# A change to a kernel

A Trainium2 kernel in raw Bass. Each change is traced through the code before it is run; then its result is given, and at the end why.

## The inputs

From the reference program:

~~~python
D_MODEL = 1024
BATCH = 1
SEQ = 256
DEPTH = 1
CHUNK = 64
D_MIX = D_MODEL
ATTN_HEADS = 8
ATTN_KV_HEADS = 2
HEAD_DIM = 64
ATTN_GROUP = ATTN_HEADS // ATTN_KV_HEADS
WINDOW = 128
WIN_CHUNKS = WINDOW // CHUNK
BAND = (WIN_CHUNKS + 1) * CHUNK
D_ATTN = ATTN_HEADS * HEAD_DIM
D_KV = ATTN_KV_HEADS * HEAD_DIM
POOL_WINDOWS = (2, 4, 8, 16)
POOL_GROUPS = len(POOL_WINDOWS)
D_POOL = D_MIX - D_ATTN
POOL_GROUP_DIM = D_POOL // POOL_GROUPS
D_IN = D_ATTN + 2 * D_KV + D_POOL
REL_BUCKETS = 32
REL_MAX_DIST = 128
PEER_KEYS = 128
PEER_EXPERTS = PEER_KEYS * PEER_KEYS
PEER_HEADS = 8
PEER_TOPK = 16
PEER_QDIM = 256
PEER_HALF = PEER_QDIM // 2
PEER_TOKEN_BLOCK = 128
EPS = 1e-6
NEG_INF = -1e30
N_HEADS = 8
HEAD_DIM_2 = D_MODEL // N_HEADS
ATTN_WIDTH = N_HEADS * HEAD_DIM_2
ROT_DIM = HEAD_DIM_2 // 4
ROPE_THETA = 500000.0
MOBA_BLOCK = 256
MOBA_TOPK = 3
Q_CHUNK = 32
LRU_WIDTH = D_MODEL
LRU_BLOCKS = 4
LRU_BLOCK_WIDTH = LRU_WIDTH // LRU_BLOCKS
CONV_WIDTH = 4
LRU_C = 8.0
def setup_inputs(seed=0):
    out = dict(first_inputs(seed))
    for name, value in second_inputs(seed + 1).items():
        if name != "x":
            out[name + "_2"] = value
    return out
def setup_inputs(seed=0):
    import zlib
    import numpy as np
    out = dict(_drawn_inputs(seed))
    spreads = {}
    factors = {'norm1_g': 3.441,
     'q_norm_g': 8.0,
     'k_norm_g': 8.0,
     'attn_sinks': 8.0,
     'pool_scale': 11.863,
     'norm2_g': 56.696,
     'b_rg_a_2': 64.0,
     'b_rg_i_2': 64.0,
     'rel_bias': 3.382,
     'attn_pre_norm_2': 6.232,
     'attn_post_norm_2': 32.027,
     'conv_b_2': 43.223,
     'mlp_pre_norm_2': 28.8,
     'mlp_post_norm_2': 33.855}
    for name, (base, spread) in spreads.items():
        noise = np.random.default_rng([zlib.crc32(name.encode()), seed]).standard_normal(out[name].shape)
        drawn = base * np.exp(spread * noise) if base else spread * noise
        out[name] = jnp.asarray(drawn.astype(out[name].dtype))
    for name, factor in factors.items():
        out[name] = (out[name] * factor).astype(out[name].dtype)
    return out
~~~

## The kernel

This version passes the check below. Parts that the changes do not touch are left out, as marked.

~~~python
import math
from contextlib import ExitStack
import numpy as np
import concourse.bass as bass
from concourse import mybir
F32 = mybir.dt.float32
F32R = mybir.dt.float32r
U32 = mybir.dt.uint32
ALU = mybir.AluOpType
ACT = mybir.ActivationFunctionType
AX = mybir.AxisListType.X
P = 128
SEQ = 256
NT = SEQ // P
D = 1024
NC_ = D // P
EPS = 1e-6
NEG = -1e30
FLT_LOW = -3.0e38
HEADS = 8
KV = 2
HD = 64
QK_COLS = (HEADS + KV) * HD
CHUNK = 64
REL_LO = -(P + P - 1)
REL_N = 384
POOL_WINDOWS = (2, 4, 8, 16)
PH = 8
TOPK = 16
NKEYS = 128
SLOTS = NT * TOPK
TOPK_STAGES = 16
ROT = 32
HD2 = 128
RING = 4
SPLIT = 4
# ... lines 37 to 43 stand in the diff
SPLIT_LATE = W_PQ + QUERIES_FIRST + 2
PRIOR = {13: 5, 14: 6, 15: 7, 16: 4, 17: 9, 18: 8, 19: 9, 20: 12, 21: 13, 22: 14, 23: 15, 24: 16}
OWN_HOME = (8, 9, 10, 11, 12, 114, 115)
W_BA, W_BL, W_OUT2, W_MLP, W_END = 90, 98, 106, 114, 178
F_P, F_PQ, F_X2, F_QK2, F_RG, F_G2, F_GATES = 0, 2, 18, 26, 42, 58, 66
F_BA, F_BL, F_UP = 82, 90, 98
C_N1, C_PS, C_AP, C_CW, C_CB, C_BA, C_BI, C_LAM, C_MP, C_QG, C_END = 0, 8, 12, 20, 52, 60, 68, 76, 84, 92, 94
def bc(ap, axis, n):
    a = ap.unsqueeze(axis)
    shape = list(a.shape)
    shape[axis] = n
    return a.broadcast_to(shape)
def topk_at(h, t):
    return (t if h == 0 else h + 1) * TOPK_STAGES
def xn_at(k, t, half=1):
    if k == 0:
        return t + 1
    if k == 2:
        return 7 if t == 0 else 8 + half
    return (2 if k == 1 else 9) + 2 * t + half + 1
def p_at(b, t, hh=0):
    return 4 + t if b else 1 if t == 0 else 2 + hh
HALVES = [slice(0, 512), slice(512, 1024)]
PARTS = [(2, 1), (3, 0), (3, 1), (4, 0), (4, 1), (5, 0), (5, 1)]
def part_at(r, t):
    return 2 * PARTS.index((r, t))
def norm_at(r, t):
    return 6 + 2 * t + (r - 3) if r in (3, 4) else 2 * r + t
def build(nc, A, out):
    ctx = ExitStack()
    with ctx:
        def sb(name, shape, dt=F32):
            return ctx.enter_context(nc.sbuf_tensor(name, shape, dt))
        def sem(name):
            return ctx.enter_context(nc.semaphore(name))
        ps = ctx.enter_context(nc.psum_tensor("ps", [P, 8, 512], F32))
        def banks(b, n=1):
            return ps[:, b:b + n, :].rearrange("p b n -> p (b n)")
# ... lines 82 to 100 left out
        ident = sb("ident", [P, P])
# ... lines 102 to 104 left out
        iota16 = sb("iota16", [P, TOPK])
# ... lines 106 to 110 left out
        root_spare = sb("root_spare", [P, 1])
        eps_col = sb("eps_col", [P, 1])
# ... lines 113 to 141 left out
        uv_ring = view(arena, 0, GRING, 2 * D)
# ... lines 143 to 149 left out
        sc_all = view(arena2, 0, PH, 4 * NKEYS)
        subk = view(arena2, 4096, 2 * PH, NKEYS)
# ... lines 152 to 170 left out
        cand2 = view(bias_flat, 1536, NT, 256)
        diag = view(prob, 0, GRING, P)
        eq = view(prob, 1024, 4, TOPK, TOPK)
        vals = sb("vals", [P, NT, 2, TOPK])
        ixu = sb("ixu", [P, 4, TOPK], U32)
        ixf = sb("ixf", [P, 4, TOPK])
        best = sb("best", [P, NT, TOPK])
        posu = sb("posu", [P, NT, TOPK], U32)
        poshl = sb("poshl", [P, NT, 2, TOPK], U32)
        posf = sb("posf", [P, NT, 2, TOPK])
        dec = sb("dec", [P, NT, 2, TOPK])
        idx_all = sb("idx_all", [P, PH, SLOTS], U32)
        nbest = sb("nbest", [P, NT])
        ex = sb("ex", [P, 2, NT, TOPK])
        exs = sb("exs", [P, 2, NT])
        exr = sb("exr", [P, 2, NT])
        gates = sb("gates", [P, 2, SLOTS])
        acts = sb("acts", [P, 2 * SLOTS])
        gel = sb("gel", [P, 2 * SLOTS])
        wts = sb("wts", [P, 2 * SLOTS])
        rel_dram = nc.dram_tensor("rel_scratch", (HEADS, REL_N), F32).ap()
        x_ld = [sem(f"x_ld{t}") for t in range(NT)]
        cols_ld, sinks_ld, pool_ld, row_ld, cst_ld, subk_ld = map(
            sem, ("cols_ld", "sinks_ld", "pool_ld", "row_ld", "cst_ld", "subk_ld"))
        rel_st, bias_ld, out_st = map(sem, ("rel_st", "bias_ld", "out_st"))
        w_ready = [sem(f"w_ready{i}") for i in range(RING)]
        w_used, w_hi, w_lo, rgw_ld = map(sem, ("w_used", "w_hi", "w_lo", "rgw_ld"))
        const_ready = sem("const_ready")
        spare_set = sem("spare_set")
        sq_done, root_done, inv_done = map(sem, ("sq_done", "root_done", "inv_done"))
        part_sq, gained_done, first_half_done = map(sem, ("part_sq", "gained_done", "first_half_done"))
        xn_done, tr_done, xT_act, xT_dve = map(sem, ("xn_done", "tr_done", "xT_act", "xT_dve"))
        rel_mm, rel_cp = sem("rel_mm"), sem("rel_cp")
        qksq_done, v1_done, qkms, qkroot, qkinv_s, qn_done = map(
            sem, ("qksq_done", "v1_done", "qkms", "qkroot", "qkinv_s", "qn_done"))
        rg_done, proj_evac, gated_evac = map(sem, ("rg_done", "proj_evac", "gated_evac"))
        qkT_done, qkT_evac = sem("qkT_done"), sem("qkT_evac")
        pool_mm, q_pool_done, band_mm, pool_evac, pool_lo = map(
            sem, ("pool_mm", "q_pool_done", "band_mm", "pool_evac", "pool_lo"))
        q0_mm, q0_rows, q0_turned, q0_evac = map(sem, ("q0_mm", "q0_rows", "q0_turned", "q0_evac"))
        sc0_done, sc0_evac, half_sq = map(sem, ("sc0_done", "sc0_evac", "half_sq"))
        s_done, s_evac, mx_step, negm_done, exp_done, den_step, p_done = map(
            sem, ("s_done", "s_evac", "mx_step", "negm_done", "exp_done", "den_step", "p_done"))
        pT_done, pT_evac, pv_done, aT_done, aT_lo = map(
            sem, ("pT_done", "pT_evac", "pv_done", "aT_done", "aT_lo"))
        mix_added = sem("mix_added")
        spx, spa = sem("spx"), sem("spa")
        sc_done, sc_evac = sem("sc_done"), sem("sc_evac")
        tk, half_decoded = sem("tk"), sem("half_decoded")
        ex_done, gates_done = sem("ex_done"), sem("gates_done")
        uv_ready = [sem(f"uv_ready{i}") for i in range(GRING)]
        dots_done, gel_done, w_done, diag_made, v_used = map(
            sem, ("dots_done", "gel_done", "w_done", "diag_made", "v_used"))
        x2_done = sem("x2_done")
        v2_act, v2_dve = sem("v2_act"), sem("v2_dve")
        swap_ld = [sem(f"swap_ld{n}") for n in range(2)]
        rope_step, rope_done, g_evac = map(sem, ("rope_step", "rope_done", "g_evac"))
        conv_step, a_done, th_done, lru_step, sqrt_done, hl_done, hid_sq = map(
            sem, ("conv_step", "a_done", "th_done", "lru_step", "sqrt_done", "hl_done", "hid_sq"))
        hl_hi, hl_lo = sem("hl_hi"), sem("hl_lo")
        gt_step, merged_done, sums_done = sem("gt_step"), sem("merged_done"), sem("sums_done")
        post_step, hid_done = map(sem, ("post_step", "hid_done"))
# ... lines 233 to 240 left out
        def split_pair(n):
            if n in (W_P + 2, W_P + 3):
                return pq_hl[:, n - W_P - 2]
            if n in (W_PQ, W_PQ + 1):
                return pq_hl[:, n - W_PQ]
            if n in (W_OUT, W_OUT + 1):
                return late_hl[:, n - W_OUT]
            if n in (W_OUT + 2, W_PQ + 2) or n >= W_MLP and (n - W_MLP) % 16 == 0:
# ... lines 249 to 258 left out
        def turn_cols(n, count):
            at = n % (2 * SLOTS)
            return slice(at, at + count)
        def uv_slot(n):
            return uv_ring[:, uv_at[n % GRING], :]
# ... lines 264 to 266 left out
        passed = {nc.gpsimd.engine: sem("passed_pool"), nc.vector.engine: sem("passed_dve")}
        block = ctx.enter_context(nc.Block())
        @block.sync
        def _(sp_):
            for t in range(NT):
                sp_.dma_start(x[:, t, :], A["x"][:, t, :]).then_inc(x_ld[t], 16)
            for n in range(RING):
                sp_.dma_start(ring[:, n, :], A["weights"][n]).then_inc(w_ready[n], 16)
            def next_weight(n):
                sp_.wait_ge(w_lo, n - RING + 1)
                sp_.dma_start(ring[:, n % RING, :], A["weights"][n]).then_inc(w_ready[n % RING], 16)
# ... lines 278 to 290 left out
            last = PH * SLOTS - 1
            sp_.wait_ge(uv_ready[last % GRING], 16 * (last // GRING + 1))
            with sp_.Fori(0, (W_END - W_X2) // RING) as j:
                for s in range(RING):
                    n = W_X2 + s
                    sp_.wait_ge(w_lo, j * RING + (n - RING + 1))
                    sp_.dma_start(ring[:, n % RING, :], A["weights"][j * RING + n]).then_inc(w_ready[n % RING], 16)
        @block.gpsimd
        def _(pool):
            pool.memset(ident[:], 0.0).then_inc(const_ready, 1)
            pool.memset(causal[:], 0.0).then_inc(const_ready, 1)
            pool.memset(root_spare[:], 0.0).then_inc(spare_set, 1)
            pool.memset(eps_col[:], EPS).then_inc(spare_set, 1)
            pool.iota(iota16[:], [[1, TOPK]], base=0, channel_multiplier=0,
                      allow_small_or_imprecise_dtypes=True).then_inc(const_ready, 1)
            pool.wait_ge(const_ready, 3)
            pool.affine_select(out=ident[:], in_=ident[:], compare_op=ALU.not_equal, fill=1.0, base=0,
# ... lines 308 to 310 left out
            def split_lo(n, i=None, step=8):
                if i is None:
                    pool.wait_ge(w_hi, n + 1)
                else:
                    hold(pool, w_hi, i * step + (n + 1))
                pair = split_pair(n)
                pool.tensor_tensor(pair[:, 1], raw(n), pair[:, 0].bitcast(F32), ALU.subtract).then_inc(w_lo, 1)
            for n in range(W_PQ + QUERIES_FIRST):
                split_lo(n)
            def gather(h, c):
                n = h * SLOTS + c
                if n >= GRING:
                    pool.wait_ge(v_used, n - GRING + 1)
                pool.indirect_dma_start(uv_slot(n), None, A["peer_uv"],
                                        bass.IndirectOffsetOnAxis(idx_all[:, h, c:c + 1], 0))\
                    .then_inc(uv_ready[n % GRING], 16)
            for h in range(PH):
                for c in range(SLOTS):
                    if h == 0 and c == 0:
                        pool.wait_ge(band_mm, 2)
                        pool.wait_ge(half_decoded, 9)
                    elif h == 0 and c == TOPK:
                        pool.wait_ge(half_decoded, 18)
                    elif h == 0 and c % (TOPK // 2) == 0:
                        pool.wait_ge(tk, topk_at(0, c // TOPK) + TOPK_STAGES)
                    elif c == 0:
                        pool.wait_ge(tk, topk_at(h, 0) + TOPK_STAGES)
                    if h == 0 and c == 1:
                        pool.wait_ge(pv_done, 4)
                    if h == 0 and c == 4:
                        pool.wait_ge(w_used, W_OUT + 2)
# ... lines 342 to 350 stand in the diff
                split_lo(n)
            with pool.Fori(0, (W_MLP - W_X2) // 8 - 1) as i:
                for n in range(W_X2 + 8, W_X2 + 16):
                    split_lo(n, i)
            with pool.Fori(0, (W_END - W_MLP) // 16) as i:
                for n in range(W_MLP, W_MLP + 16):
                    split_lo(n, i, 16)
        @block.scalar
        def _(act):
            act.dma_start(cols[:], A["cols"]).then_inc(cols_ld, 16)
            act.dma_start(onehot[:], A["onehot"]).then_inc(cst_ld, 16)
            act.dma_start(rel_sb[:], A["rel_bias"]).then_inc(cst_ld, 16)
            def square_sum(t, src):
                act.activation(xn[:, t, :], src, ACT.Square, accum_out=ssq[:, t:t + 1]).then_inc(sq_done, 1)
            def load_table(func):
                act.activation(root_spare[:], root_spare[:], func)
            def load_root_table():
                load_table(ACT.Sqrt)
            def square_root(r, t):
                act.wait_ge(sq_done, norm_at(r, t) + 1)
                eps = eps_col[:]
                if r == 1:
                    act.wait_ge(half_sq, 2 * t + 2)
                    eps = half_eps[:, t:t + 1]
                if (r, t) in PARTS:
                    act.wait_ge(part_sq, part_at(r, t) + 2)
                    eps = part_eps[:, t:t + 1]
                act.activation(root[:, t:t + 1], ssq[:, t:t + 1], ACT.Sqrt, bias=eps,
                               scale=1.0 / D).then_inc(root_done, 1)
            def first_half_square(r, t, src):
                act.activation(xn[:, t, 0:512], src, ACT.Square, accum_out=part_ssq[:, t:t + 1]).then_inc(part_sq, 1)
                act.wait_ge(part_sq, part_at(r, t) + 1)
                act.activation(part_eps[:, t:t + 1], part_ssq[:, t:t + 1], ACT.Identity, bias=eps_col[:],
                               scale=1.0 / D).then_inc(part_sq, 1)
            def second_half_square(t, src):
                act.activation(xn[:, t, 512:D], src, ACT.Square, accum_out=ssq[:, t:t + 1]).then_inc(sq_done, 1)
            def split_hi(n, i=None, step=8):
                def at(value, scale):
                    return value if i is None else i * scale + value
                act.wait_ge(w_ready[n % RING], at(16 * (n // RING + 1), step // RING * 16))
                if n >= SPLIT and n not in OWN_HOME:
                    act.wait_ge(w_used, at(PRIOR.get(n, n - SPLIT) + 1, step))
                act.activation(split_pair(n)[:, 0], raw(n), ACT.Identity).then_inc(w_hi, 1)
            def evac_xT(k, t, gain, chunks=range(NC_)):
                for c in chunks:
# ... lines 396 to 410 left out
            split_hi(0)
            square_root(0, 1)
            evac_xT(0, 0, C_N1)
            split_hi(1)
            evac_xT(0, 1, C_N1)
            for n in range(2, W_P):
                split_hi(n)
# ... lines 418 to 420 left out
            for n in range(W_P, W_P + 3):
                split_hi(n)
# ... lines 423 to 430 left out
            split_hi(W_P + 3)
            act.wait_ge(qkms, 1)
            act.activation(qk_root[:], qk_ss[:], ACT.Sqrt, bias=eps_col[:], scale=1.0 / HD).then_inc(qkroot, 1)
            act.wait_ge(spx, 2)
            act.activation(sp[:, 1, :], sp[:, 0, :], ACT.Exp).then_inc(spa, 1)
# ... lines 436 to 445 left out
            split_hi(W_OUT)
            pool_features(1)
            split_hi(W_OUT + 1)
# ... lines 449 to 451 left out
            split_hi(W_OUT + 2)
            split_hi(W_OUT + 3)
# ... lines 454 to 456 left out
            def exponentials(b, t, midway=None):
                act.wait_ge(negm_done, 2 * b + t + 1)
                for h in range(HEADS):
# ... lines 460 to 462 left out
                    i = act.activation(to, prob_view(t)[:, h, :], ACT.Exp,
                                       bias=negm[:, t, h:h + 1], accum_out=den[:, t, h:h + 1])
                if b == 0:
                    i = act.activation(esink(t), sinkm[:, t, :], ACT.Exp)
# ... lines 467 to 490 left out
            split_hi(W_OUT + 4)
# ... lines 492 to 494 left out
            split_hi(W_OUT + 5)
            for kv in range(KV):
                heads_out(0, kv)
            for n in range(W_OUT + 6, W_PQ + QUERIES_FIRST):
                split_hi(n)
            exponentials(0, 1)
            load_root_table()
            def mix_square(t):
# ... lines 503 to 506 left out
                act.activation(half_eps[:, t:t + 1], half_ssq[:, t:t + 1], ACT.Identity, bias=eps_col[:],
# ... lines 508 to 515 left out
            def query(m):
                act.wait_ge(w_used, W_PQ + m + 1)
                act.activation(qpT[:, m // 2 % 2, m % 2, :], banks((F_PQ + m) % 2)[:, 0:SEQ],
                               ACT.Identity).then_inc(proj_evac, 1)
            def first_queries(t):
                if t == 0:
                    act.wait_ge(q0_mm, 1)
                else:
                    act.wait_ge(w_used, W_PQ + 2)
# ... lines 525 to 533 left out
            def gate_exps(h, tiles=range(NT)):
# ... lines 535 to 537 left out
                for t in tiles:
                    act.activation(ex[:, h % 2, t, :], best[:, t, :], ACT.Exp, bias=nbest[:, t:t + 1],
                                   accum_out=exs[:, h % 2, t:t + 1]).then_inc(ex_done, 1)
            def x2_square(t):
                if t == 0:
                    act.wait_ge(v_used, PH * SLOTS - TOPK)
                    act.activation(xn[:, 0, :], banks(2, 2), ACT.Square, accum_out=ssq[:, 0:1]).then_inc(sq_done, 1)
                else:
                    act.wait_ge(first_half_done, 1)
                    first_half_square(2, 1, banks(4))
                    act.wait_ge(v_used, PH * SLOTS)
                    second_half_square(1, banks(5))
            def weights(n, count, turn):
                act.wait_ge(dots_done, n + count)
                act.activation(gel[:, turn_cols(n, count)], acts[:, turn_cols(n, count)], ACT.Gelu).then_inc(gel_done, 1)
                act.wait_ge(w_done, turn)
                for m in range(n, n + count):
                    if m >= GRING:
                        act.wait_ge(v_used, m - GRING + 1)
                    act.activation(diag[:, m % GRING, :], ident[:], ACT.Identity,
                                   scale=wts[:, turn_cols(m, 1)]).then_inc(diag_made, 1)
            def pair_weights(h, p):
                n = h * SLOTS + 2 * p
                if n == PH * SLOTS - 2:
                    weights(n, 1, n // 2 + 1)
                    weights(n + 1, 1, n // 2 + 2)
                else:
                    weights(n, 2, n // 2 + 1)
            first_queries(0)
            evac_probT(0, range(2, 4))
            act.wait_ge(band_mm, 2)
            evac_probT(0, range(4, 6))
# ... lines 570 to 593 stand in the diff
                        query(QUERIES_FIRST + 1)
                    if h == 0 and p == 6:
                        scores_out(1)
                        gate_exps(0, range(1, 2))
                    late, step = divmod(h * SLOTS + 2 * p - LATE_FROM, SLOTS_PER_QUERY)
                    m = QUERIES_FIRST + 2 + late
                    if late >= 0 and step == 0 and m < 2 * PH - AHEAD:
                        split_hi(W_PQ + m + AHEAD)
                    if late >= 0 and step == SLOTS_PER_QUERY - 2 and m <= 2 * PH:
                        if m < 2 * PH:
                            query(m)
                        if late and m % 2 == 0:
                            scores_out(m // 2 - 1)
                    if h < PH - 1 and p == 11:
                        gate_exps(h + 1)
                    if h == PH - 1 and p == 0:
                        act.wait_ge(tk, topk_at(PH - 1, 0) + TOPK_STAGES)
                        act.dma_start(rope_cos, A["rope_cos"]).then_inc(cst_ld, 16)
                        act.dma_start(rope_sin, A["rope_sin"]).then_inc(cst_ld, 16)
                    if h == PH - 1 and p == 10:
                        x2_square(0)
                        square_root(2, 0)
                    if h == PH - 1 and p in (13, 14):
                        evac_xT(2, 0, C_AP, range(4 * (p - 13), 4 * (p - 12)))
            load_root_table()
            x2_square(1)
            square_root(2, 1)
            split_hi(W_X2)
            evac_xT(2, 1, C_AP)
            act.dma_start(rg_w, A["rg_weights"]).then_inc(rgw_ld, 16)
            for n in range(W_X2 + 1, W_X2 + AHEAD):
                split_hi(n)
            act.dma_start(row_gain[:], A["attn_post"].broadcast_to([P, D])).then_inc(row_ld, 16)
            for m in range(8):
                split_hi(W_X2 + m + AHEAD)
# ... lines 629 to 640 left out
            for m in range(16):
                split_hi(W_QK2 + m + AHEAD)
                if m == 8:
                    swap_rows(0)
                if m == 15:
                    load_table(ACT.Sigmoid)
# ... lines 647 to 656 left out
            split_hi(W_G2 + AHEAD)
            act.wait_ge(proj_evac, F_RG + 16)
            act.wait_ge(rope_done, 1)
            for c in range(8):
                act.activation(a_buf[:, c, :], Rg[:, c, :], ACT.Exp, scale=s8[:, c:c + 1]).then_inc(a_done, 1)
                if c % 4 == 3:
                    split_hi(W_G2 + AHEAD + 1 + c // 4)
            for c in range(8):
                act.wait_ge(a_done, c + 1)
                act.activation(Rg[:, c, :], Rg[:, c, :], ACT.Tanh, scale=s8n[:, c:c + 1]).then_inc(th_done, 1)
                if c % 4 == 3:
                    split_hi(W_G2 + AHEAD + 3 + c // 4)
            for n in range(W_G2 + AHEAD + 5, W_V2 + AHEAD):
                split_hi(n)
            for t in range(NT):
                exponentials(1, t)
                split_hi(W_V2 + AHEAD + t)
            for n in range(W_V2 + AHEAD + 2, W_V2 + AHEAD + 5):
                split_hi(n)
            act.wait_ge(g_evac, 8)
            act.activation(projT[:, 24:32, :], projT[:, 24:32, :], ACT.Gelu_apprx_tanh).then_inc(proj_evac, 8)
            for n in range(W_V2 + AHEAD + 5, W_GATES + AHEAD):
                split_hi(n)
            load_table(ACT.Sigmoid)
            act.wait_ge(w_used, W_V2 + 8)
            act.copy(v2[:, 0, :], banks(4, 2)).then_inc(v2_act, 1)
            def gate_evacs(first):
                for m in range(first, first + 8):
                    split_hi(W_GATES + m + AHEAD)
# ... lines 686 to 697 left out
            split_hi(W_BA + AHEAD)
            act.wait_ge(hl_done, 1)
            act.wait_ge(w_used, W_GATES + 16)
            for m in range(8):
                act.activation(xT[:, 0, m, :], xc[:, m, :], ACT.Identity).then_inc(hl_hi, 1)
                split_hi(W_BA + AHEAD + 1 + m)
            for n in range(W_BA + AHEAD + 9, W_MLP + 2):
                split_hi(n)
# ... lines 706 to 732 left out
            split_hi(W_MLP + 2)
            def mlp_turn(i):
                for m in range(16):
                    if not isinstance(i, int):
                        split_hi(W_MLP + m + AHEAD, i, 16)
                    elif W_MLP + 16 * i + m + AHEAD < W_END:
                        split_hi(W_MLP + 16 * i + m + AHEAD)
# ... lines 740 to 755 left out
        def _(dve):
# ... lines 757 to 772 left out
            def split_lo(pair, c, src):
                return dve.tensor_tensor(pair[:, 1, c, :], src, pair[:, 0, c, :].bitcast(F32), ALU.subtract)
# ... lines 775 to 801 left out
            def softplus():
                count = [2]
                def chain(i):
                    count[0] += 1
                    i.then_inc(spx, 1)
                    dve.wait_ge(spx, count[0])
# ... lines 808 to 930 left out
            def decode(h, stage, tiles, ks):
# ... lines 932 to 934 left out
                if stage == 0:
                    dve.tensor_scalar(poshl[:, ts, 0, ks], posu[:, ts, ks], 4, None, ALU.logical_shift_right)
                    return dve.tensor_scalar(poshl[:, ts, 1, ks], posu[:, ts, ks], TOPK - 1, None, ALU.bitwise_and)
                if stage == 1:
                    return dve.tensor_copy(posf[:, ts, :, ks], poshl[:, ts, :, ks])
                if stage == 2:
                    return dve.tensor_tensor(eq[:, rs, ks, :],
                                             bc(posf[:, ts].rearrange("p t h k -> p (t h) k")[:, :, ks], 3, TOPK),
                                             bc(bc(iota16[:], 1, n), 1, 2 * len(tiles)), ALU.is_equal)
                if stage == 3:
                    return dve.tensor_tensor(eq[:, rs, ks, :], eq[:, rs, ks, :], bc(ixf[:, rs], 2, n), ALU.mult)
                if stage == 4:
# ... lines 947 to 951 left out
            def topk_stage(h, stage, tiles=(0, 1), ks=slice(0, TOPK)):
# ... lines 953 to 956 left out
                if stage == 0:
# ... lines 958 to 963 left out
                else:
                    dve.wait_ge(tk, topk_at(h, tiles[0]) + stage)
                if stage == 0:
                    pass
                elif stage == 1:
                    for r, t, half in lanes:
                        i = dve.max_index(ixu[:, r, 0:8], vals[:, t, half, 0:8], sc[:, r, :])
                elif stage == 2:
                    for r, t, half in lanes:
                        i = dve.match_replace(scw2[:, r, :], vals[:, t, half, 0:8], sc[:, r, :], FLT_LOW)
                elif stage == 3:
                    for r, t, half in lanes:
                        i = dve.max(vals[:, t, half, 8:16], scw2[:, r, :])
                elif stage == 4:
                    for r, t, half in lanes:
                        i = dve.max_index(ixu[:, r, 8:16], vals[:, t, half, 8:16], scw2[:, r, :])
                elif stage == 5:
                    for t in tiles:
                        dve.tensor_tensor(cand[:, t, :].rearrange("p (a b) -> p a b", b=TOPK),
                                          bc(vals[:, t, 0, :], 2, TOPK), bc(vals[:, t, 1, :], 1, TOPK), ALU.add)
                    i = dve.tensor_copy(ixf[:, rs], ixu[:, rs])
                elif stage == 6:
                    for t in tiles:
                        i = dve.max(best[:, t, 0:8], cand[:, t, :])
                elif stage == 7:
# ... lines 989 to 992 left out
                elif stage == 8:
                    for t in tiles:
                        i = dve.max(best[:, t, 8:16], cand2[:, t, :])
                elif stage == 9:
                    for t in tiles:
                        i = dve.max_index(posu[:, t, 8:16], best[:, t, 8:16], cand2[:, t, :])
                else:
                    i = decode(h, stage - 10, tiles, ks)
                i.then_inc(tk, 1)
            half = TOPK // 2
# ... lines 1003 to 1018 left out
                step(5, dve.tensor_copy(posf[:, t, :, top], poshl[:, t, :, top]))
                if t == 0:
                    dve.wait_ge(pT_done, 6)
                step(6, dve.tensor_tensor(eq[:, pair, top, 0:half], bc(posf[:, t, :, top], 3, half),
                                          bc(bc(iota16[:, top], 1, half), 1, 2), ALU.is_equal))
                step(7, dve.tensor_tensor(eq[:, pair, top, 0:half], eq[:, pair, top, 0:half],
                                          bc(ixf[:, pair, top], 2, half), ALU.mult))
                step(8, dve.tensor_reduce(dec[:, t, :, top], eq[:, pair, top, 0:half], AX, ALU.add))
                step(9, decode(0, 5, (t,), top))
            def next_eight(t, steps):
                for k in steps:
                    if k < 4:
                        topk_stage(0, k + 2, (t,))
                    elif k == 4:
                        dve.wait_ge(tk, topk_at(0, t) + 6)
                        dve.tensor_scalar(nbest[:, t:t + 1], best[:, t, 0:1], -1.0, None, ALU.mult).then_inc(tk, 1)
                        dve.match_replace(cand2[:, t, :], best[:, t, 0:half], cand[:, t, :], FLT_LOW).then_inc(tk, 1)
                    else:
                        topk_stage(0, k + 3, (t,), slice(half, TOPK))
            def gates_at(h, t):
                return t + 1 if h == 0 else h + 2
            def make_gates(h, tiles=(0, 1)):
                ts = slice(tiles[0], tiles[-1] + 1)
                n = gates_at(h, tiles[-1])
                dve.wait_ge(ex_done, tiles[0] + 1 if h == 0 else (h + 1) * NT)
                dve.reciprocal(exr[:, h % 2, ts], exs[:, h % 2, ts]).then_inc(gt_step, 1)
                dve.wait_ge(gt_step, n)
# ... lines 1046 to 1055 stand in the diff
                        topk_stage(h + 1, stage)
            def expert_dot(h, c):
                n = h * SLOTS + c
                u = uv_slot(n)[:, 0:D]
                dve.wait_ge(uv_ready[n % GRING], 16 * (n // GRING + 1))
                dve.tensor_tensor_reduce(u, u, xn[:, c // TOPK, :], 1.0, 0.0, ALU.mult, ALU.add,
                                         acts[:, turn_cols(n, 1)]).then_inc(dots_done, 1)
                topk_steps(h, c)
            def weights(h, c, count, turn):
                n = h * SLOTS + c
                dve.wait_ge(gates_done, gates_at(h, c // TOPK))
                dve.wait_ge(gel_done, turn)
                dve.tensor_tensor(wts[:, turn_cols(n, count)], gates[:, h % 2, c:c + count], gel[:, turn_cols(n, count)],
                                  ALU.mult).then_inc(w_done, 1)
            def expert_pair(h, p):
                c, turn = 2 * p, h * SLOTS // 2 + p + 1
                expert_dot(h, c)
                if turn == PH * SLOTS // 2:
                    weights(h, c, 1, turn)
                expert_dot(h, c + 1)
                if turn == PH * SLOTS // 2:
                    weights(h, c + 1, 1, turn + 1)
                else:
                    weights(h, c, 2, turn)
            def keep_sums(t):
                dve.tensor_copy(x[:, t, :], banks(2 + 2 * t, 2)).then_inc(x2_done, 1)
            first_eight(0)
            next_eight(0, range(0, 2))
            pooled_lo(1)
# ... lines 1085 to 1105 stand in the diff
                        make_gates(0, (1,))
                    if h == PH - 1 and p == 11:
                        rstd(2, 0)
                        normalised(0, banks(2, 2))
                        keep_sums(0)
                    if h == PH - 1 and p in (13, 14):
                        evac_xT(2, 0, C_AP, range(4 * (p - 13), 4 * (p - 12)))
                    if h == 4 and p == 12:
                        softplus()
                if h < PH - 1:
                    make_gates(h + 1)
            rstd(2, 1)
            normalised_halves(1, banks(4, 2))
            evac_xT(2, 1, C_AP)
            keep_sums(1)
            for m in range(8):
                for back in (1, 2, 3):
                    if back == 1:
                        dve.wait_ge(proj_evac, F_X2 + m + 1)
                    else:
                        dve.wait_ge(conv_step, 3 * m + back - 1)
                    dve.scalar_tensor_tensor(out=xc[:, m, back:], in0=banks((F_X2 + m) % 2)[:, 0:SEQ - back],
                                             scalar=cols[:, C_CW + 8 * (3 - back) + m:C_CW + 8 * (3 - back) + m + 1],
                                             in1=xc[:, m, back:], op0=ALU.mult, op1=ALU.add).then_inc(conv_step, 1)
            dve.wait_ge(cst_ld, 64)
            for n in range(2):
# ... lines 1132 to 1173 left out
            for n, b in enumerate((2, 3, 6, 7)):
                dve.wait_ge(aT_done, 4 + n + 1)
                c = slice(2 * n, 2 * n + 2)
                split_lo(yT, c, banks(b).rearrange("p (a b) -> p a b", a=2)).then_inc(aT_lo, 1)
            for m in range(8):
# ... lines 1179 to 1182 left out
                split_lo(xT, m, xc[:, m, :]).then_inc(hl_lo, 1)
            for m in range(8):
# ... lines 1185 to 1192 left out
                split_lo(yT, m, both).then_inc(merged_done, 1)
# ... lines 1194 to 1220 left out
            with dve.Fori(0, 4) as i:
                for m in range(8):
# ... lines 1223 to 1227 left out
                    split_lo(yT, m, hid[:, m, :]).then_inc(hid_done, 1)
# ... lines 1229 to 1234 left out
        def _(pe):
            def transposes(k, t):
                for c in range(NC_):
                    if c % 4 == 0:
                        pe.wait_ge(xn_done, xn_at(k, t, c // 4))
                    i = pe.transpose(tr_banks(k, t)[:, c * P:(c + 1) * P],
                                     xn[:, t, c * P:(c + 1) * P], ident[:])
# ... lines 1242 to 1284 left out
            def row_products_by_tile(weights, lhs, ready):
                for n, (w_at, chunk) in enumerate(weights):
                    ready(chunk)
                    w = weight(w_at)
                    for half in range(2):
                        i = row_half(w, lhs(chunk, 0), 0, half, False, n == len(weights) - 1)
                        if n == len(weights) - 1:
                            i.then_inc(sums_done, 1)
                for half in range(2):
                    for n, (w_at, chunk) in enumerate(weights):
                        i = row_half(weight(w_at), lhs(chunk, 1), 1, half, False, n == len(weights) - 1)
# ... lines 1296 to 1334 left out
            def q_transposes(t):
                for j in range(4):
                    i = pe.transpose(banks(2 + 2 * t)[:, j * P:(j + 1) * P], qn[:, t, j, :], ident[:])
# ... lines 1338 to 1362 left out
            for t in range(NT):
                i = pe.transpose(banks(3)[:, t * P:(t + 1) * P], qn[:, t, 4, :], ident[:])
# ... lines 1365 to 1382 left out
            def prob_transposes(b, groups=range(6)):
                for g in groups:
# ... lines 1385 to 1388 left out
                    for n in range(4):
                        i = pe.transpose(banks(turn_bank(b, g))[:, n * P:(n + 1) * P],
                                         prob_view(t)[:, 4 * hh + n, kt * P:(kt + 1) * P], ident[:])
# ... lines 1392 to 1420 left out
            def keep_busy(count, bank):
                for _ in range(count):
                    pe.matmul(banks(bank)[:, 0:SEQ], ident[:], causal[:], start=True, stop=True)
# ... lines 1424 to 1426 left out
            keep_busy(3, 3)
            def first_queries(t):
                for c in range(NC_):
                    w = weight(W_PQ + c // 4)
# ... lines 1431 to 1438 left out
            def turn_queries(t):
                pe.wait_ge(q0_rows, t + 1)
                for m in range(2):
                    i = pe.transpose(banks(6 * t + 1)[:, m * P:(m + 1) * P], q_rows[t][:, m * P:(m + 1) * P], ident[:])
                i.then_inc(q0_turned, 1)
            def first_scores(t):
                pe.wait_ge(q0_evac, t + 1)
                for m in range(2):
                    i = pe.matmul(banks(6 * t)[:, (2 + m) * P:(3 + m) * P], q0T[t][:, m, :], subk[:, m, :],
                                  start=True, stop=True)
                i.then_inc(sc0_done, 1)
            transposes(1, 0)
            keep_busy(2, 3)
            first_queries(0).then_inc(q0_mm, 1)
            prob_transposes(0, range(2, 3))
            turn_queries(0)
            prob_transposes(0, range(3, 4))
            pe.wait_ge(subk_ld, 16)
            first_scores(0)
            pe.wait_ge(q_pool_done, 2)
            prob_transposes(0, range(4, 6))
            pool_means(1)
            pe.wait_ge(pT_evac, 6)
            for kv in range(KV):
                values(1, kv)
            for n in range(4):
                pool_rows(n, 1)
# ... lines 1466 to 1472 stand in the diff
                hh, p = m // 2, m % 2
                pe.wait_ge(proj_evac, F_PQ + m + 1)
                if hh == 2 and p == 0:
                    pe.wait_ge(sc0_evac, 2)
                if hh >= 3 and p == 0:
                    pe.wait_ge(sc_evac, hh - 2)
                for t in range(NT):
                    j = pe.matmul(banks(6 + hh % 2)[:, (2 * t + p) * P:(2 * t + p + 1) * P],
                                  qpT[:, hh % 2, p, t * P:(t + 1) * P], subk[:, m, :], start=True, stop=True)
                if p == 1:
                    j.then_inc(sc_done, 1)
            def expert(n):
                h, c = divmod(n, SLOTS)
                t = c // TOPK
                pe.wait_ge(diag_made, n + 1)
# ... lines 1488 to 1513 stand in the diff
                m = QUERIES_FIRST + 2 + late
                if late >= 0 and step == 1 and m <= 2 * PH:
                    if late:
                        key_scores(m - 1)
                    if m < 2 * PH:
                        query_product(m)
                if n == PH * SLOTS - 7:
                    transposes(2, 0)
            pe.wait_ge(x2_done, 1)
            transposes(2, 1)
            for m in range(8):
                f = F_X2 + m
                product(f, W_X2 + m, fresh_xTc(2) if m == 0 else xTc,
                        evacuated(f) if m < 2 else (lambda: pe.wait_ge(conv_step, 3 * (m - 1))))
            for m in range(16):
                f = F_QK2 + m
                product(f, W_QK2 + m, xTc,
                        evacuated(f) if m >= 2 else (lambda: pe.wait_ge(conv_step, 3 * (8 + m - 1))))
            pe.wait_ge(conv_step, 24)
            pe.wait_ge(rgw_ld, 16)
            for kind in range(2):
                for m in range(8):
                    f = F_RG + 8 * kind + m
                    g, jc = m // 2, m % 2
                    w = rg_w[:, 2 * kind + g // 2, :]
                    pe.wait_ge(proj_evac, f - 1)
# ... lines 1540 to 1623 left out
def kernel(**inputs):
    import concourse.bacc as _bacc
    from concourse.bass_utils import run_bass_kernel_spmd as _run
# ... lines 1627 to 1663 left out
    arrays = {
        "x": g["x"][0].reshape(NT, P, D).transpose(1, 0, 2),
        "weights": np.concatenate(stream),
# ... lines 1667 to 1674 left out
        "subkeys": g["peer_subkeys"][0].reshape(2 * PH, NKEYS, P).transpose(2, 0, 1),
# ... lines 1676 to 1681 left out
    assert arrays["weights"].shape[0] == W_END
# ... lines 1683 to 1692 left out
~~~

## The check

Each version is built for the chip and then run in the instruction-level simulator with its race detector on. The run must end, and the outputs must be finite and agree with the reference within bounds. A version can fail by a data race, a semaphore race, a deadlock, NaN or inf, wrong values, a read of memory that it has not written, or a refusal by the build. The simulator fills memory that was never written with NaN and refuses most reads of bytes that still belong to an earlier tile. The race detector takes semaphore waits and drains, with what follows from them, as order. Queue order serves between TensorE's matmuls and transposes, except in the row-tile case below; on another engine it does not order a compute instruction's write after an earlier compute instruction's read, whatever the distance. It also counts as data races, when nothing orders them, two engines on one PSUM bank and 32-partition quadrant, reads included; two matmuls from different row tiles of one tiling mode into one bank and quadrant; and two Pool instructions in which different Q7 cores both read or both write the same 16 partitions, the cores being counted from each operand's start partition. A wait on an engine's compute instruction covers its earlier compute instructions. Most reads of SBUF or PSUM bytes last written under another tensor's name are refused, padding included.

## Change 1, to the kernel above

~~~diff
--- before.py
+++ after.py
@@ -37,7 +37,8 @@
 AHEAD = 3
 QUERIES_FIRST = 2
 SLOTS_PER_QUERY = 6
-LATE_FROM = 12
+LATE_FROM = 18
+RESIDUAL_AT = 99
 GRING = 8
 W_Q, W_KV, W_P, W_OUT, W_PQ = 0, 4, 6, 10, 18
 W_X2, W_QK2, W_G2, W_V2, W_GATES = 34, 42, 58, 66, 74
@@ -342,9 +343,9 @@
                     if h == 0 and c == 6:
                         pool.wait_ge(w_used, W_OUT + 8)
                     gather(h, c)
-                    if h == 0 and c in (9, 11):
-                        split_lo(W_PQ + QUERIES_FIRST + (c - 9) // 2)
-                    late = (h * SLOTS + c - GRING - SLOTS_PER_QUERY) / SLOTS_PER_QUERY
+                    if h == 0 and c in (14, 17):
+                        split_lo(W_PQ + QUERIES_FIRST + (c - 14) // 3)
+                    late = (h * SLOTS + c - LATE_FROM - 2) / SLOTS_PER_QUERY
                     if late in range(W_X2 - SPLIT_LATE):
                         split_lo(SPLIT_LATE + int(late))
             for n in range(W_X2, W_X2 + 8):
@@ -570,24 +571,28 @@
             pooled_out(1)
             for kv in range(KV):
                 heads_out(1, kv)
-            for n in range(W_PQ + QUERIES_FIRST, SPLIT_LATE):
-                split_hi(n)
+            load_table(ACT.Exp)
             gate_exps(0, range(0, 1))
             load_table(ACT.Gelu)
             pair_weights(0, 0)
             load_root_table()
             mix_square(1)
+            load_table(ACT.Gelu)
             pair_weights(0, 1)
             evac_xT(1, 1, None)
-            split_hi(SPLIT_LATE)
-            split_hi(SPLIT_LATE + 1)
+            pair_weights(0, 2)
+            for n in range(W_PQ + QUERIES_FIRST, SPLIT_LATE):
+                split_hi(n)
             first_queries(1)
             for h in range(PH):
                 for p in range(SLOTS // 2):
-                    if h == 0 and p < 2:
+                    if h == 0 and p < 3:
                         continue
                     pair_weights(h, p)
                     if h == 0 and p == 3:
+                        for n in range(SPLIT_LATE, SPLIT_LATE + 2):
+                            split_hi(n)
+                    if h == 0 and p == 4:
                         query(QUERIES_FIRST)
                         split_hi(SPLIT_LATE + 2)
                     if h == 0 and p == 5:
@@ -1046,10 +1051,10 @@
                 dve.tensor_tensor(gates[:, h % 2, :].rearrange("p (t k) -> p t k", t=NT)[:, ts], ex[:, h % 2, ts],
                                   bc(exr[:, h % 2, ts], 2, TOPK), ALU.mult).then_inc(gates_done, 1)
             def topk_steps(h, c):
-                if h == 0 and c == 7:
+                if h == 0 and c == 8:
                     first_eight(1)
-                elif h == 0 and 8 <= c < 13:
-                    next_eight(1, range((0, 3, 5, 7, 10)[c - 8], (3, 5, 7, 10, 13)[c - 8]))
+                elif h == 0 and 9 <= c < 14:
+                    next_eight(1, range((0, 3, 5, 7, 10)[c - 9], (3, 5, 7, 10, 13)[c - 9]))
                 elif h < PH - 1:
                     stage = c if h else c - 14
                     if 0 <= stage < TOPK_STAGES:
@@ -1085,21 +1090,24 @@
             for kv in range(KV):
                 heads_lo(1, kv)
             next_eight(0, range(2, 13))
-            make_gates(0, (0,))
             expert_dot(0, 0)
             expert_dot(0, 1)
+            make_gates(0, (0,))
+            weights(0, 0, 2, 1)
             mix_add(1, 0)
-            weights(0, 0, 2, 1)
             expert_dot(0, 2)
             mix_add(1, 1)
             expert_dot(0, 3)
             rstd(1, 1)
             normalised(1, with_gain=True)
             weights(0, 2, 2, 2)
+            expert_dot(0, 4)
+            expert_dot(0, 5)
             evac_xT(1, 1, None)
+            weights(0, 4, 2, 3)
             for h in range(PH):
                 for p in range(SLOTS // 2):
-                    if h == 0 and p < 2:
+                    if h == 0 and p < 3:
                         continue
                     expert_pair(h, p)
                     if h == 0 and p == 7:
@@ -1466,7 +1474,7 @@
             head_rows(1)
             def residual(t):
                 for half in range(2):
-                    pe.matmul(banks(2 + 2 * t + half), ident[:], x[:, t, half * 512:(half + 1) * 512], start=True, stop=False)
+                    pe.matmul(banks(2 + 2 * t + half), ident[:], x[:, t, half * 512:(half + 1) * 512], start=False, stop=False)
             def query_product(m):
                 product(F_PQ + m, W_PQ + m, xTc, evacuated(F_PQ + m))
             def key_scores(m):
@@ -1488,26 +1496,30 @@
                 for half in range(2):
                     j = pe.matmul(banks(2 + 2 * t + half), diag[:, n % GRING, :],
                                   uv_slot(n)[:, D + half * 512:D + (half + 1) * 512],
-                                  start=False, stop=(h == PH - 1 and c % TOPK == TOPK - 1))
+                                  start=(h == 0 and c % TOPK == 0), stop=(h == PH - 1 and c % TOPK == TOPK - 1))
                     if n == PH * SLOTS - 1 and half == 0:
                         j.then_inc(first_half_done, 1)
                 j.then_inc(v_used, 1)
-            residual(0)
             expert(0)
             expert(1)
             pe.wait_ge(sc0_evac, 1)
+            keep_busy(4, 1)
             transposes(1, 1)
             expert(2)
+            expert(3)
             first_queries(1)
-            expert(3)
+            expert(4)
+            expert(5)
             turn_queries(1)
-            residual(1)
+            expert(6)
             first_scores(1)
-            for n in range(4, PH * SLOTS):
+            for n in range(7, PH * SLOTS):
                 expert(n)
-                if n in (5, 8):
-                    query_product(QUERIES_FIRST + (n - 5) // 3)
-                if n == 11:
+                if n in (RESIDUAL_AT, RESIDUAL_AT + TOPK):
+                    residual(n % SLOTS // TOPK)
+                if n in (8, 11):
+                    query_product(QUERIES_FIRST + (n - 8) // 3)
+                if n == 13:
                     for m in range(QUERIES_FIRST, QUERIES_FIRST + 2):
                         key_scores(m)
                 late, step = divmod(n - LATE_FROM, SLOTS_PER_QUERY)
~~~

### Trace

1. The hunks in order.
   - Constants: `LATE_FROM` 12 to 18, new `RESIDUAL_AT = 99`.
   - Pool: `split_lo(20)` and `split_lo(21)` move to after gathers 14 and 17. The late splits move to n = 20, 26, ..., 86 (`w_lo`, `w_hi`).
   - Scalar: pair 2 goes ahead of `first_queries(1)`. `split_hi(20..24)` and the table loads are moved, and `query(2)` goes to p == 4.
   - DVE `topk_steps`: `first_eight(1)` at c = 8, `next_eight(1)` at c = 9..13.
   - DVE prologue: `make_gates(0, (0,))` after two dots, and pair 2 unrolled.
   - PE `residual`: `start=False` on banks 2 to 5.
   - PE `expert`: `start=True` at n = 0 and n = 16. New `keep_busy(4, 1)`, expert 6 before `first_scores(1)`, query products after experts 8 and 11, key scores 2 and 3 after 13, residuals at n = 99 and 115.

2. Do the residuals reach the right banks? 99 % 32 // 16 = 0 gives `residual(0)` on banks 2 and 3. 115 % 32 = 19 gives `residual(1)` on banks 4 and 5. Expert 0 opens banks 2 and 3, and expert 16 opens banks 4 and 5, each half its own bank with `start=True`. The Trainium skill's PSUM page says that a matmul without `first_mm` adds where the bit is set. The bits are set over all 512 columns, so x is added and not lost. `keep_sums` rewrites `x[:, 0, :]` only at h = 7, long after n = 115. The values hold.

3. Does `keep_busy(4, 1)` hit a bank in use? In the printed lines bank 1 last held the turned queries of tile 0. `first_scores(0)` waited for `q0_evac` 1, and `pe.wait_ge(sc0_evac, 1)` stands in front of the new call. The next users of bank 1 in the printed lines are PE products. `tr_banks` is in left-out lines, but the transposes that write it run on the same engine. No conflict shows.

4. Can the early weights stall? Ring load 22 wants `w_lo` 19 and load 23 wants 20; the first Pool loop supplies 20. `split_lo(20)` follows gather 14, which needs `v_used` 7, so experts 0 to 6. `query_product(2)` stands after expert 8, so this is met. `split_lo(21)` follows gather 17, which needs `v_used` 10. `query_product(3)` stands after expert 11, also met. Gather 16 needs `half_decoded` 18, which comes from `first_eight(1)` inside dot 8.

5. `first_eight(1)` needs `first_scores(1)`, which now stands behind expert 6. Expert 6 needs `diag_made` 7 from scalar pair 3, hence dots 6 and 7 and `w_done` 4. DVE issues all of these before dot 8, so the shift from 7 to 8 matches. On scalar, pair 3 follows `first_queries(1)`. Part of that body is left out: if it waited for `sc0_done` 2 it would close a cycle, but the printed lines do not show such a wait.

6. Head 1 scores: `query(2)` runs at p == 4, after diagonals 8 and 9, and PE's product follows expert 8. `query(3)` runs at p == 5, and its product follows expert 11. Key scores follow expert 13, whose diagonal is made by pair 6, and `scores_out(1)` comes right after that pair. DVE takes `topk_stage(1, 0)` at c = 14. Pair 6 needs only dots 12 and 13, so the order is sound, with no slack to spare.

7. Head 2 scores, with `LATE_FROM` 18. PE runs `late, step = divmod(n - LATE_FROM, SLOTS_PER_QUERY)` with action at step 1:
   - n = 19: late 0, `query_product(4)`.
   - n = 25: late 1, `key_scores(4)`, `query_product(5)`.
   - n = 31: late 2, `key_scores(5)`, `query_product(6)`.

   Scalar acts at step 4: n = 22 is `query(4)`, n = 28 is `query(5)`, and n = 34 is `query(6)` then, because m = 6 is even, `scores_out(2)`. n = 34 is h = 1, p = 1, and the call stands after `pair_weights(1, 1)`.

8. When does DVE want those scores? `stage = c if h else c - 14`, then `topk_stage(h + 1, stage)`. At h = 1, c = 0 this is `topk_stage(2, 0)`, called inside `expert_dot(1, 0)`, n = 32. Under the old constant, scalar issued `scores_out(2)` at n = 12 + 12 + 4 = 28, before n = 32. Now it comes at 34.

9. Does anything let DVE pass? The stage-0 wait itself is in left-out lines. `scores_out` is paired with `sc_evac`: PE's `pe.wait_ge(sc_evac, hh - 2)` shows that it counts heads from 1. Stage 0 is the first use of head 2's scores, and stages 1 and 2 read `sc` again. A correct stage 0 therefore waits for `sc_evac` 2.
   - DVE: dot 32 is done, and it waits for `sc_evac` 2 before dot 33.
   - Scalar: `pair_weights(1, 0)` calls `weights(32, 2, 17)`, whose `act.wait_ge(dots_done, n + count)` asks for 34. Only 33 dots are done.
   - `scores_out(2)` lies after that pair and after the next one, which asks for 36.

   Each in-order engine waits on the other. PE stops at expert 32 for `diag_made` 33, and Pool soon stops on `v_used`.

10. Later heads: `scores_out(3)` comes at late 4, n = 46, against a need at n = 64, and the margin grows by 20 per head. Only head 2 is caught. The late splits end at n = 86 with weight 33. PE's last product, m = 15, is late 11 at n = 85, and needs weight 33, whose `split_lo` follows gather 86. That gather needs `v_used` 79, so it is free.

11. Weighing: the cycle at n = 32 does not depend on timing, since both engines reach it in program order. The changed PSUM flags and the new bank 1 writes look sound. The remaining doubt is the unseen stage-0 wait: without it DVE would read scores not yet copied out, a fault too. The forecast is a hang in the second head of the expert loop.

Verdict before the run: it deadlocks (chance of passing: 5 in 100).

### Result

The version failed with a data race.

~~~text
RaceCondition: Single-core race (core 0)
READ(root_spare) without proper synchronization with prior op WRITE(root_spare) which is Activation instruction #119, but this READ is only synchronized with Activation instructions through #118.
Prior Instruction I-1637 : ACT Activation out=[dt.float32@root_spare_set:[[1, 128], [1, 1]]] in=[dt.float32@root_spare_set:[[1, 128], [1, 1]], 0, 1, 0] func=ActivationFunctionType.Exp 
Current Instruction I-1640 : ACT Activation out=[dt.float32@root_spare_set:[[1, 128], [1, 1]]] in=[dt.float32@root_spare_set:[[1, 128], [1, 1]], 0, 1, 0] func=ActivationFunctionType.Gelu 
~~~

## Trying a fix

The message reports that the Gelu table load reads `root_spare`, last written by Activation instruction #119, the Exp table load, while only #118 is covered. The change added `load_table(ACT.Exp)`. After it come the exponential of `gate_exps(0, range(0, 1))` and `load_table(ACT.Gelu)`, with no wait on anything from #119 on. Scalar queue order does not serve. The exponential raises `ex_done` after #119, so waiting for 1 there covers it and keeps the preload. The later Gelu load follows `mix_square(1)`, which likely waits on its own `half_sq`. Step 9 names a second, hidden fault: `topk_stage(2, 0)` inside dot 32 precedes `scores_out(2)` after pair 34, which needs 36 dots. Starting stages at c = 4 puts 37 dots ahead and keeps `LATE_FROM`.

~~~diff
--- before.py
+++ after.py
@@ -574,4 +574,5 @@
             load_table(ACT.Exp)
             gate_exps(0, range(0, 1))
+            act.wait_ge(ex_done, 1)
             load_table(ACT.Gelu)
             pair_weights(0, 0)
@@ -1057,5 +1058,5 @@
                     next_eight(1, range((0, 3, 5, 7, 10)[c - 9], (3, 5, 7, 10, 13)[c - 9]))
                 elif h < PH - 1:
-                    stage = c if h else c - 14
+                    stage = c - 4 if h else c - 14
                     if 0 <= stage < TOPK_STAGES:
                         topk_stage(h + 1, stage)
~~~

The wait covers the Exp load, and no one else raises `ex_done` before it, so it cannot block on a later step. The top-k stages of later heads now run at c = 4 to 19, before `gate_exps(h + 1)` at p = 11 and before the next head's gathers need them. Risks are left-out waits: the body of `mix_square`, and a `first_queries(1)` that might wait for scores behind expert 6. These seem unlikely, so a pass is favoured. Chance of passing: 72 in 100.

The patched version deadlocked.

~~~text
DeadlockException: Deadlock detected!
simulate(): machine quiescent with 53 timeline(s) still parked — deadlock:
  core 0 I-106: parked on SemWait { wait: SyncWait { sync_type: semaphore, id: 117, ant_name: Some("w_lo"), wait_mode: sem_ge_imm, wait_value: Some(21), wait_reg: None }, receive_overhead_ns: 0 }
  core 0 I-10705: parked on DeviceAcquire { device: Engine { engine: DVE, component: WAIT_STAGE }, role: OTHER, parts: DeviceParts { mask: 65535, mode: 0 } }
  core 0 I-1689: parked on SemWait { wait: SyncWait { sync_type: semaphore, id: 153, ant_name: Some("sc0_done"), wait_mode: sem_ge_imm, wait_value: Some(2), wait_reg: None }, receive_overhead_ns: 8 }
  core 0 I-1691: parked on DeviceAcquire { device: Engine { engine: Activation, component: WAIT_STAGE }, role: OTHER, parts: DeviceParts { mask: 65535, mode: 0 } }
[cut]
~~~

### A second try, on top of the first

The first race no longer stops the run, and a second fault that it hid now shows, the one the first forecast named as a risk. The message, cut after four entries, has a wait for `sc0_done` at 2 with an Activation instruction parked behind it, and the ring load of weight 24 waiting for `w_lo` 21. The scalar wait is likely in the left-out body of `first_queries(1)`, the case that step 5 left open. `sc0_done` reaches 2 only by `first_scores(1)`, which the change put behind `expert(6)`. Expert 6 needs `diag_made` 7 from scalar pair 3, which follows `first_queries(1)`: a cycle. `w_lo` 21 follows from it, as gather 14 needs expert 6. One repair is to issue the scores before expert 6; experts 4 and 5 stay, since pair 2 precedes.

~~~diff
--- before.py
+++ after.py
@@ -1513,6 +1513,6 @@
             expert(5)
             turn_queries(1)
+            first_scores(1)
             expert(6)
-            first_scores(1)
             for n in range(7, PH * SLOTS):
                 expert(n)
~~~

Of the diagonals, the PE now needs only `diag_made` 6 before `first_scores(1)`, which scalar pair 2 gives ahead of `first_queries(1)`, so the cycle is open. Expert 6 then frees gather 14, `split_lo(20)` and the load of weight 24. The product after expert 8 and the key scores after 13 keep their supplies, and head 2 keeps its shifted stages. A race or a stall in code not yet reached, such as the late residuals or left-out waits, remains possible. Chance of passing: 77 in 100.

The patched version passed the check.

The run confirms that the race and the cycle are gone; the patched version was not run on a chip. The `ex_done` wait adds order that the check asks for, and the swap opens the cycle. Given up are expert 6 ahead of `first_scores(1)`, and heads 2 to 7 start top-k four dots later, although step 10 finds only head 2 caught. That shift guessed at the left-out stage-0 wait and was never run alone. The first forecast's "These seem unlikely" proved false for `first_queries(1)`.

## Why change 1 failed

The check's rule decides: waits and drains, with what follows from them, count as order, and among compute instructions queue order serves only between TensorE's matmuls and transposes, except in the row-tile case. Here the Gelu load reads `root_spare` after the Exp load wrote it, with no wait that covers the Exp load. Before the change no Exp load stood there. The Trainium skill's VectorE page reports stale same-engine reads without a semaphore. Here `root_spare` is only a dummy operand of table loads, so a stale value would reach no result. For this race the added wait only quiets the check; no result depends on it.

The second fault follows from in-order issue: an engine that stops at a wait issues nothing behind it, so an increment it waits for must not depend on its own later work. Before the change `first_scores(1)` stood behind expert 3, whose diagonal pair 1 made ahead of `first_queries(1)`. That the wait for `sc0_done` at 2 stands in `first_queries(1)` is inferred: those lines are left out, and the message and the pass after the swap fit it.

The trace in hindsight. Step 1 passed over the table loads as "moved", while the change adds two, an Exp load and a second Gelu load. No later step looked at their shared operand, so the first failure was missed.

Step 5 traced the right cycle and named the wait that would close it, but set it aside because the printed lines do not show that wait. Step 11 then called the stage-0 wait the remaining doubt, with this one still open. The verdict of a deadlock was borne out only once the race was mended, and at this earlier point.

The counts of steps 7 to 9 are right: `scores_out(2)` at n = 34 against stage 0 at n = 32. That cycle rests on a stage-0 wait in left-out lines, and it was mended before any run reached it, so no run shows it. The patched version puts that stage behind dot 36 (h = 1, c = 4), when 37 dots are issued; the last pair ahead of `scores_out(2)` needs only 36.

To carry over. When a table load or other dummy instruction is added on an engine other than TensorE, check its scratch operand like any buffer: find the wait or explicit drain that covers the last write before it is read, and the one that covers the earlier reads and writes before it is written. When a producer is moved behind later work, treat an unseen wait for it as present until the order is shown to be safe with it.
